# Post-norm residual and next-phase weight prefetch: affine moved to reload, first units split in two stages, Vector order pinned in the down-projection tail

A Trainium2 kernel in Tile, reviewed for correctness before it was run.

## The reference

~~~python
import math
import jax, jax.numpy as jnp
from jax import lax
import numpy as np
D_MODEL = 1024
BATCH = 1
SEQ = 512
DEPTH = 4
N_MIXERS = 3
CHUNK = 64
LN_EPS = 1e-5
RMS_EPS = 1e-6
L2_EPS = 1e-6
DN_ALPHA = (2 * DEPTH) ** 0.25
DN_BETA = (8 * DEPTH) ** -0.25
D_FF = ((8 * D_MODEL + 3 * 256 - 1) // (3 * 256)) * 256
GDN_DK = 128
GDN_DV = 128
GDN_HEADS = D_MODEL // GDN_DK
GDN_KEY = GDN_HEADS * GDN_DK
GDN_VAL = GDN_HEADS * GDN_DV
GDN_CONV = 4
GDN_QKV = 2 * GDN_KEY + GDN_VAL
GDN_IN = GDN_QKV + GDN_VAL + 2 * GDN_HEADS
HGRN_DK = 128
HGRN_HEADS = D_MODEL // HGRN_DK
HGRN_DV = D_MODEL // HGRN_HEADS
HGRN_IN = 4 * D_MODEL
GLA_HEADS = 4
GLA_KEY = D_MODEL // 2
GLA_DK = GLA_KEY // GLA_HEADS
GLA_VAL = D_MODEL
GLA_DV = GLA_VAL // GLA_HEADS
GLA_RANK = 16
GLA_TAU = 16.0
GLA_IN = 2 * GLA_KEY + 2 * GLA_VAL + GLA_RANK
N_GDN = (DEPTH + 2) // 3
N_HGRN = (DEPTH + 1) // 3
N_GLA = DEPTH // 3
kernel_name = "hybrid_gdn_hgrn2_gla_deepnorm"
F32 = jnp.float32
def layer_norm(x, g, b):
    xf = x.astype(F32)
    mu = jnp.mean(xf, -1, keepdims=True)
    var = jnp.mean(jnp.square(xf - mu), -1, keepdims=True)
    return ((xf - mu) * lax.rsqrt(var + LN_EPS) * g + b).astype(x.dtype)
def gated_rms_norm(o, gate, w):
    of = o.astype(F32)
    y = of * lax.rsqrt(jnp.mean(of * of, -1, keepdims=True) + RMS_EPS) * w
    return y * jax.nn.silu(gate.astype(F32))
def l2_normalize(t):
    t = t.astype(F32)
    return t * lax.rsqrt(jnp.sum(t * t, -1, keepdims=True) + L2_EPS)
def causal_depthwise_conv(x, w):
    K, C = w.shape
    return lax.conv_general_dilated(
        x, w[:, None, :].astype(x.dtype), window_strides=(1,), padding=[(K - 1, 0)],
        dimension_numbers=('NWC', 'WIO', 'NWC'), feature_group_count=C)
def to_chunks(t):
    B, T, H = t.shape[:3]
    return jnp.moveaxis(t.reshape(B, T // CHUNK, CHUNK, H, *t.shape[3:]), 3, 1)
def from_chunks(t):
    B, H, N, C, d = t.shape
    return jnp.moveaxis(t, 1, 3).reshape(B, N * C, H, d)
def lead(t):
    return jnp.moveaxis(t, 2, 0)
def chunk_gated_delta_rule(q, k, v, beta, g):
    B, T, H, dk = q.shape
    dv = v.shape[-1]
    q, k, v = to_chunks(q.astype(F32)), to_chunks(k.astype(F32)), to_chunks(v.astype(F32))
    beta, g = to_chunks(beta.astype(F32)), to_chunks(g.astype(F32))
    G = jnp.cumsum(g, axis=-1)
    incl = jnp.tril(jnp.ones((CHUNK, CHUNK), bool))
    strict = jnp.tril(jnp.ones((CHUNK, CHUNK), bool), -1)
    decay = jnp.exp(jnp.where(incl, G[..., :, None] - G[..., None, :], -jnp.inf))
    kb = k * beta[..., None]
    L = jnp.where(strict, jnp.einsum('bhncd,bhnsd->bhncs', kb, k) * decay, 0.0)
    rhs = jnp.concatenate([v * beta[..., None], kb * jnp.exp(G)[..., None]], axis=-1)
    sol = lax.linalg.triangular_solve(L + jnp.eye(CHUNK, dtype=F32), rhs, left_side=True, lower=True)
    u, w = sol[..., :dv], sol[..., dv:]
    a_qk = jnp.einsum('bhncd,bhnsd->bhncs', q, k) * decay
    q_dec = q * jnp.exp(G)[..., None]
    G_last = G[..., -1:]
    k_dec = k * jnp.exp(G_last - G)[..., None]
    g_last = jnp.exp(G_last[..., 0])
    def step(S, inp):
        u_c, w_c, a_c, q_c, k_c, gl_c = inp
        v_new = u_c - jnp.einsum('bhcd,bhde->bhce', w_c, S)
        o_c = jnp.einsum('bhcd,bhde->bhce', q_c, S) + jnp.einsum('bhcs,bhse->bhce', a_c, v_new)
        S = S * gl_c[..., None, None] + jnp.einsum('bhcd,bhce->bhde', k_c, v_new)
        return S, o_c
    S0 = jnp.zeros((B, H, dk, dv), F32)
    _, o = lax.scan(step, S0, (lead(u), lead(w), lead(a_qk), lead(q_dec), lead(k_dec), lead(g_last)))
    return from_chunks(jnp.moveaxis(o, 0, 2))
def chunk_gla(q, k, v, g):
    B, T, H, dk = q.shape
    dv = v.shape[-1]
    q, k, v, g = (to_chunks(t.astype(F32)) for t in (q, k, v, g))
    G = jnp.cumsum(g, axis=-2)
    G_last = G[..., -1:, :]
    q_dec = q * jnp.exp(G)
    k_dec = k * jnp.exp(G_last - G)
    g_last = jnp.exp(G_last)
    incl = jnp.tril(jnp.ones((CHUNK, CHUNK), bool))[..., None]
    def step(S, inp):
        q_c, k_c, v_c, G_c, qd_c, kd_c, gl_c = inp
        rel = jnp.exp(jnp.where(incl, G_c[..., :, None, :] - G_c[..., None, :, :], -jnp.inf))
        a = jnp.einsum('bhcd,bhsd,bhcsd->bhcs', q_c, k_c, rel)
        o_c = jnp.einsum('bhcd,bhde->bhce', qd_c, S) + jnp.einsum('bhcs,bhse->bhce', a, v_c)
        S = S * gl_c[..., 0, :, None] + jnp.einsum('bhcd,bhce->bhde', kd_c, v_c)
        return S, o_c
    S0 = jnp.zeros((B, H, dk, dv), F32)
    xs = (lead(q), lead(k), lead(v), lead(G), lead(q_dec), lead(k_dec), lead(g_last))
    _, o = lax.scan(step, S0, xs)
    return from_chunks(jnp.moveaxis(o, 0, 2))
def gated_deltanet(x, w_in, conv_w, a_log, dt_bias, norm_w, w_out):
    B, T, _ = x.shape
    p = x @ w_in
    qkv, z, b, a = jnp.split(p, [GDN_QKV, GDN_QKV + GDN_VAL, GDN_QKV + GDN_VAL + GDN_HEADS], axis=-1)
    qkv = jax.nn.silu(causal_depthwise_conv(qkv, conv_w))
    q, k, v = jnp.split(qkv, [GDN_KEY, 2 * GDN_KEY], axis=-1)
    q = l2_normalize(q.reshape(B, T, GDN_HEADS, GDN_DK)) * (GDN_DK ** -0.5)
    k = l2_normalize(k.reshape(B, T, GDN_HEADS, GDN_DK))
    v = v.reshape(B, T, GDN_HEADS, GDN_DV)
    beta = jax.nn.sigmoid(b.astype(F32))
    g = -jnp.exp(a_log.astype(F32)) * jax.nn.softplus(a.astype(F32) + dt_bias.astype(F32))
    o = chunk_gated_delta_rule(q, k, v, beta, g)
    o = gated_rms_norm(o, z.reshape(B, T, GDN_HEADS, GDN_DV), norm_w.astype(F32))
    return o.reshape(B, T, GDN_VAL).astype(x.dtype) @ w_out
def hgrn2(x, w_in, lb, norm_w, w_out):
    B, T, _ = x.shape
    q, f, i, r = jnp.split(x @ w_in, 4, axis=-1)
    q = jax.nn.silu(q.astype(F32)).reshape(B, T, HGRN_HEADS, HGRN_DK) * (HGRN_DK ** -0.5)
    log_f = jnp.logaddexp(jnp.log(lb), jnp.log1p(-lb) + jax.nn.log_sigmoid(f.astype(F32)))
    k = -jnp.expm1(log_f)
    shp_k = (B, T, HGRN_HEADS, HGRN_DK)
    o = chunk_gla(q, k.reshape(shp_k), i.reshape(B, T, HGRN_HEADS, HGRN_DV), log_f.reshape(shp_k))
    o = gated_rms_norm(o, r.reshape(B, T, HGRN_HEADS, HGRN_DV), norm_w.astype(F32))
    return o.reshape(B, T, D_MODEL).astype(x.dtype) @ w_out
def gla(x, w_in, w_gk2, b_gk, norm_w, w_out):
    B, T, _ = x.shape
    q, k, v, r, gk = jnp.split(x @ w_in, [GLA_KEY, 2 * GLA_KEY, 2 * GLA_KEY + GLA_VAL, 2 * GLA_KEY + 2 * GLA_VAL], axis=-1)
    g = jax.nn.log_sigmoid((gk @ w_gk2 + b_gk).astype(F32)) / GLA_TAU
    shp_k = (B, T, GLA_HEADS, GLA_DK)
    q = q.astype(F32).reshape(shp_k) * (GLA_DK ** -0.5)
    o = chunk_gla(q, k.reshape(shp_k), v.reshape(B, T, GLA_HEADS, GLA_DV), g.reshape(shp_k))
    o = gated_rms_norm(o, r.reshape(B, T, GLA_HEADS, GLA_DV), norm_w.astype(F32))
    return o.reshape(B, T, GLA_VAL).astype(x.dtype) @ w_out
def swiglu(x, w_in, w_down):
    gate, up = jnp.split(x @ w_in, 2, axis=-1)
    return (jax.nn.silu(gate) * up) @ w_down
def setup_inputs(seed: int = 0) -> dict:
    key = jax.random.key(seed)
    ks = jax.random.split(key, 22)
    nrm = lambda k, shape, s: jax.random.normal(k, shape, F32) * s
    x = jax.random.normal(ks[0], (BATCH, SEQ, D_MODEL), F32)
    gdn_w_in = nrm(ks[1], (N_GDN, D_MODEL, GDN_IN), D_MODEL ** -0.5)
    gdn_conv_w = nrm(ks[2], (N_GDN, GDN_CONV, GDN_QKV), GDN_CONV ** -0.5)
    gdn_a_log = jnp.log(jax.random.uniform(ks[3], (N_GDN, GDN_HEADS), F32, 1.0, 16.0))
    dt = jnp.exp(jax.random.uniform(ks[4], (N_GDN, GDN_HEADS), F32, math.log(1e-3), math.log(1e-1)))
    gdn_dt_bias = dt + jnp.log(-jnp.expm1(-dt))
    gdn_norm_w = 1.0 + nrm(ks[5], (N_GDN, GDN_DV), 0.02)
    gdn_w_out = nrm(ks[6], (N_GDN, GDN_VAL, D_MODEL), GDN_VAL ** -0.5 * DN_BETA)
    hgrn_w_in = nrm(ks[7], (N_HGRN, D_MODEL, HGRN_IN), D_MODEL ** -0.5)
    hgrn_lb_logits = nrm(ks[8], (DEPTH, HGRN_HEADS * HGRN_DK), 0.5)
    hgrn_norm_w = 1.0 + nrm(ks[9], (N_HGRN, HGRN_DV), 0.02)
    hgrn_w_out = nrm(ks[10], (N_HGRN, D_MODEL, D_MODEL), D_MODEL ** -0.5 * DN_BETA)
    gla_w_in = nrm(ks[11], (N_GLA, D_MODEL, GLA_IN), D_MODEL ** -0.5)
    gla_w_gk2 = nrm(ks[12], (N_GLA, GLA_RANK, GLA_KEY), GLA_RANK ** -0.5)
    gla_b_gk = nrm(ks[13], (N_GLA, GLA_KEY), 0.1)
    gla_norm_w = 1.0 + nrm(ks[14], (N_GLA, GLA_DV), 0.02)
    gla_w_out = nrm(ks[15], (N_GLA, GLA_VAL, D_MODEL), GLA_VAL ** -0.5 * DN_BETA)
    mix_ln_g = 1.0 + nrm(ks[16], (DEPTH, D_MODEL), 0.02)
    mix_ln_b = nrm(ks[17], (DEPTH, D_MODEL), 0.02)
    ffn_w_in = nrm(ks[18], (DEPTH, D_MODEL, 2 * D_FF), D_MODEL ** -0.5)
    ffn_w_down = nrm(ks[19], (DEPTH, D_FF, D_MODEL), D_FF ** -0.5 * DN_BETA)
    ffn_ln_g = 1.0 + nrm(ks[20], (DEPTH, D_MODEL), 0.02)
    ffn_ln_b = nrm(ks[21], (DEPTH, D_MODEL), 0.02)
    return {"x": x, "gdn_w_in": gdn_w_in, "gdn_conv_w": gdn_conv_w, "gdn_a_log": gdn_a_log,
            "gdn_dt_bias": gdn_dt_bias, "gdn_norm_w": gdn_norm_w, "gdn_w_out": gdn_w_out,
            "hgrn_w_in": hgrn_w_in, "hgrn_lb_logits": hgrn_lb_logits, "hgrn_norm_w": hgrn_norm_w,
            "hgrn_w_out": hgrn_w_out, "gla_w_in": gla_w_in, "gla_w_gk2": gla_w_gk2, "gla_b_gk": gla_b_gk,
            "gla_norm_w": gla_norm_w, "gla_w_out": gla_w_out, "mix_ln_g": mix_ln_g, "mix_ln_b": mix_ln_b,
            "ffn_w_in": ffn_w_in, "ffn_w_down": ffn_w_down, "ffn_ln_g": ffn_ln_g, "ffn_ln_b": ffn_ln_b}
def reference(x, gdn_w_in, gdn_conv_w, gdn_a_log, gdn_dt_bias, gdn_norm_w, gdn_w_out,
              hgrn_w_in, hgrn_lb_logits, hgrn_norm_w, hgrn_w_out,
              gla_w_in, gla_w_gk2, gla_b_gk, gla_norm_w, gla_w_out,
              mix_ln_g, mix_ln_b, ffn_w_in, ffn_w_down, ffn_ln_g, ffn_ln_b):
    lb_soft = jax.nn.softmax(hgrn_lb_logits.astype(F32), axis=0)
    lb_all = jnp.cumsum(lb_soft, axis=0) - lb_soft[0]
    for i in range(DEPTH):
        kind, j = i % N_MIXERS, i // N_MIXERS
        if kind == 0:
            m = gated_deltanet(x, gdn_w_in[j], gdn_conv_w[j], gdn_a_log[j], gdn_dt_bias[j], gdn_norm_w[j], gdn_w_out[j])
        elif kind == 1:
            m = hgrn2(x, hgrn_w_in[j], lb_all[i], hgrn_norm_w[j], hgrn_w_out[j])
        else:
            m = gla(x, gla_w_in[j], gla_w_gk2[j], gla_b_gk[j], gla_norm_w[j], gla_w_out[j])
        x = layer_norm(DN_ALPHA * x + m, mix_ln_g[i], mix_ln_b[i])
        x = layer_norm(DN_ALPHA * x + swiglu(x, ffn_w_in[i], ffn_w_down[i]), ffn_ln_g[i], ffn_ln_b[i])
    return x
_drawn_inputs = setup_inputs
def setup_inputs(seed=0):
    import zlib
    import numpy as np
    out = dict(_drawn_inputs(seed))
    spreads = {}
    factors = {'gdn_norm_w': 8.0,
     'hgrn_lb_logits': 8.0,
     'hgrn_norm_w': 8.0,
     'gla_w_gk2': 3.57,
     'gla_b_gk': 8.0,
     'gla_norm_w': 8.0}
    for name, (base, spread) in spreads.items():
        noise = np.random.default_rng([zlib.crc32(name.encode()), seed]).standard_normal(out[name].shape)
        drawn = base * np.exp(spread * noise) if base else spread * noise
        out[name] = __import__('jax').numpy.asarray(drawn.astype(out[name].dtype))
    for name, factor in factors.items():
        out[name] = (out[name] * factor).astype(out[name].dtype)
    return out
~~~

## The kernel before

This version passed the check below.

Parts that the change does not touch are left out, as marked.

~~~python
from contextlib import ExitStack
from itertools import chain, repeat
import concourse.bass as bass
import concourse.tile as tile
from concourse import mybir
from concourse._compat import with_exitstack
F32 = mybir.dt.float32
F32R = mybir.dt.float32r
I32 = mybir.dt.int32
U8 = mybir.dt.uint8
AF = mybir.ActivationFunctionType
ALU = mybir.AluOpType
AX = mybir.AxisListType
PSUM = bass.MemoryType.PSUM
P = 128
T = 512
D = 1024
NT = T // P
KD = D // P
DEPTH = 4
DFF = 2816
NF = DFF // P
ALPHA = (2 * DEPTH) ** 0.25
LN_EPS = 1e-5
RMS_EPS = 1e-6
L2_EPS = 1e-6
H = 8
DK = 128
SCALE = DK ** -0.5
GLA_H = 4
GLA_TAU = 16.0
RSQRT_MAGIC = float(0x5F3759DF)
class Net:
    def __init__(self, ctx, tc, a, out):
        self.tc, self.nc, self.a, self.out = tc, tc.nc, a, out
        pool = lambda name, bufs, **kw: ctx.enter_context(tc.tile_pool(name=name, bufs=bufs, **kw))
        self.cp = pool("const", 1)
        self.raw = pool("raw", 2)
        self.wsp = pool("wsplit", 4)
        self.xp = pool("xT", 1)
        self.ar = pool("arena", 1)
        self.col = pool("cols", 2)
        self.mid = pool("mid", 1)
        self.dr = pool("dram", 2, space=bass.MemoryType.DRAM)
        self.acc = pool("acc", 4, space=PSUM)
        self.mx = pool("mx", 4, space=PSUM)
        self.n = 0
        self.deferred, self.late, self.lmask = [], [], None
        self.lo_eng = self.nc.vector
        self.xT = tuple(self.xp.tile([P, KD, T], F32R, name=n) for n in ("xTh", "xTl"))
        self.consts()
    def nm(self, s):
        self.n += 1
        return f"{s}_{self.n}"
    NRES = 8
    BUFS = {"st": 22, "sv": 5, "tr": 3, "on": 4, "vz": 6, "yy": 2}
    def t2(self, tag, shape=(P, 512), dt=F32, s="t"):
        return self.ar.tile(list(shape), dt, tag=tag, name=self.nm(s), bufs=self.BUFS[tag])
    def pair(self, dt=F32, s="yy"):
        return self.t2("yy", (P, 2, 512), dt, s)
    def big(self, dt=F32):
        return self.ar.tile([P, 4, 512], dt, tag="nt", name=self.nm("nt"), bufs=2)
    def small(self, shape, dt=F32, tag=None, s="c", bufs=None):
        kw = {"bufs": bufs} if bufs else {}
        return self.col.tile(list(shape), dt, tag=tag or s, name=self.nm(s), **kw)
    def bank(self, pool, shape, s="ps"):
        return pool.tile(list(shape), F32, tag="b", name=self.nm(s))
    def consts(self):
        nc, cp = self.nc, self.cp
        V, G = nc.vector, nc.gpsimd
        c = lambda shape, dt, name: cp.tile(shape, dt, tag=name, name=name)
# ... lines 72 to 94 left out
    PAIRS = ((1, 0), (2, 1), (3, 2), (2, 0), (3, 0), (3, 1))
    def level_masks(self):
        G = self.nc.gpsimd
        self.lmask = {}
        for b in (1, 4):
            m = P // (4 * b)
# ... lines 101 to 106 left out
            self.lmask[b] = self.cp.tile([P, 6, m, b], U8, tag=f"lm{b}", name=f"lm{b}")
            G.tensor_copy(self.lmask[b], t)
    def rsqrt(self, dst, x, n, key):
        V = self.nc.vector
# ... lines 111 to 117 left out
    def split_w(self, raw, shape, eng=None):
        nc = self.nc
        hi = self.wsp.tile(shape, F32R, tag="hi", name=self.nm("whi"))
        nc.scalar.copy(hi, raw)
        lo = self.wsp.tile(shape, F32R, tag="lo", name=self.nm("wlo"))
        (eng or nc.vector).tensor_tensor(lo, raw, hi.bitcast(F32), ALU.subtract)
        return hi, lo
    def load(self, view, shape):
        raw = self.raw.tile(shape, F32, tag="raw", name=self.nm("wraw"))
        self.nc.sync.dma_start(raw, view)
        return raw
    def funits(self, w, c0, n=2, eng=None):
        raw = self.load(w[:, c0:c0 + n * P].rearrange("(k p) c -> p k c", p=P), [P, KD, n * P])
        for j in range(n):
            yield self.split_w(raw[:, :, j * P:(j + 1) * P], [P, KD, P], eng)
    def narrow(self, view):
        nc = self.nc
        raw = self.mid.tile([P, KD, 16], F32, tag="rawb", name=self.nm("rawb"))
        nc.sync.dma_start(raw, view.rearrange("(k p) c -> p k c", p=P))
        wt = self.t2("sv", (P, KD, 48), F32R, s="wn")
        nc.gpsimd.memset(wt.bitcast(F32), 0.0)
        nc.vector.tensor_copy(wt[:, :, 0:16], raw)
        nc.vector.tensor_tensor(wt[:, :, 32:48], raw, wt[:, :, 0:16].bitcast(F32), ALU.subtract)
        return wt, None
    def proj2(self, w, c0):
        for wt in self.funits(w, c0):
            yield self.proj(wt)
    def mm3(self, out, a, b, start, stop):
        mm = self.nc.tensor.matmul
# ... lines 147 to 149 left out
        mm(out, al, bh, start=False, stop=stop)
    def proj(self, wt, m=P):
        ps = self.bank(self.acc, [P, T], "pj")
        self.proj_cols(ps, wt, slice(0, T), m)
        return ps
    def proj_cols(self, ps, wt, s, m=P):
        (wh, wl), (xh, xl) = wt, self.xT
        if wl is None:
            for k in range(KD):
                for x in (xl, xh):
                    self.nc.tensor.matmul(ps[:m, s], wh[:, k], x[:, k, s], start=k == 0 and x is xl,
                                          stop=k == KD - 1 and x is xh)
            return
        for k in range(KD):
            self.mm3(ps[:m, s], (wh[:, k], wl[:, k]), (xh[:, k, s], xl[:, k, s]), k == 0, k == KD - 1)
    def begin(self, wts):
        yield
        pss = [self.bank(self.acc, [P, T], "pj") for _ in wts]
        for i, (ps, (wt, m)) in enumerate(zip(pss, wts)):
            self.proj_cols(ps, wt, slice(0, 256), m)
            if i < 3:
                yield
        for ps, (wt, m) in zip(pss, wts):
            self.proj_cols(ps, wt, slice(256, 512), m)
        return pss
    def put_xT(self, i, src, e, gb=None):
        nc = self.nc
        xh, xl = self.xT
        ps = self.bank(self.mx, [P, 4, P], "xtp")
        for k in range(4):
            nc.tensor.transpose(ps[:, k], src[:, k * P:(k + 1) * P], self.ident)
        dst = (slice(None), slice(4 * e, 4 * e + 4), slice(i * P, (i + 1) * P))
        if gb is not None:
            t = self.t2("tr", (P, 4, P), s="xt")
            for k in range(4):
                f = 4 * e + k
                fg, fb = gb[:, f:f + 1], gb[:, KD + f:KD + f + 1]
                if k % 2:
                    nc.vector.tensor_scalar(t[:, k], ps[:, k], fg, fb, ALU.mult, ALU.add)
                else:
                    nc.scalar.activation(t[:, k], ps[:, k], AF.Identity, scale=fg, bias=fb)
            ps = t
        nc.scalar.copy(xh[dst], ps)
        done = nc.vector.tensor_tensor(xl[dst], ps, xh[dst].bitcast(F32), ALU.subtract)
        self.xT_done = done.ins
    def get_x(self):
        x = []
        for i in range(NT):
            x.append([self.t2("st", s="x") for _ in range(2)])
            for e in range(2):
                self.nc.sync.dma_start(x[i][e], self.x_dram[i * P:(i + 1) * P, e * 512:(e + 1) * 512])
        return x
    def early(self, unit):
        while self.late:
            self.late.pop(0)()
        return unit()
    def load_x(self):
        self.x_dram = self.a["x"][0]
        x = []
        def load(i):
            x.append([self.t2("st", s="x") for _ in range(2)])
            for e in range(2):
                self.nc.sync.dma_start(x[i][e], self.x_dram[i * P:(i + 1) * P, e * 512:(e + 1) * 512])
        def tr(i):
            for e in range(2):
                self.put_xT(i, x[i][e], e)
        load(0), load(1)
        with self.tc.manual_schedule(engines={mybir.EngineType.PE, mybir.EngineType.Activation}):
            tr(0), tr(1)
            self.late = [lambda: load(2), lambda: load(3)]
            next(self.nxt)
            self.early(int)
            next(self.nxt)
            tr(2)
            next(self.nxt)
            tr(3)
            next(self.nxt)
    def split_w1(self, raw, dst):
        nc = self.nc
        hi, lo = dst
        nc.scalar.copy(hi, raw)
        nc.vector.tensor_tensor(lo, raw, hi.bitcast(F32), ALU.subtract)
        return hi, lo
    def kblocks(self, w, dh, k0, k1, tags=()):
        while k0 < k1:
            n = min(4, k1 - k0)
            raw = self.load(w[k0 * P:(k0 + n) * P, dh * 512:(dh + 1) * 512].rearrange("(k p) c -> p k c", p=P),
                            [P, n, 512])
            for j in range(0, n, 2):
                m = min(2, n - j)
                if tags:
# ... lines 241 to 247 left out
                    for q in range(m):
                        yield k0 + j + q, self.split_w1(raw[:, j + q], dst[2 * q:2 * q + 2])
                    tags = tags[1:]
                    continue
                hi, lo = self.split_w(raw[:, j:j + m], [P, m, 512])
                for q in range(m):
                    yield k0 + j + q, (hi[:, q], lo[:, q])
            k0 += n
    def mm_tok(self, ps, i, kt, wt, start, stop):
        s = slice(i * P, (i + 1) * P)
        self.mm3(ps, (kt[0][:, s], kt[1][:, s]), wt, start, stop)
    def vblock(self, w, c0, dst):
        ps = [self.bank(self.acc, [P, 512], "vp") for _ in range(NT)]
        xh, xl = self.xT
        for k, wt in self.kblocks(w[:, c0:c0 + 512], 0, 0, KD):
# ... lines 263 to 267 left out
            if k % 2:
                yield
    def down_part(self, kt, w, k0, dh, pool, alpha):
        ps = [self.bank(pool, [P, 512], "dn") for _ in range(NT)]
# ... lines 272 to 281 left out
    def down_norm(self, kt, w, k0, pools, alpha, g, b, to_dram, to_out, rtags):
# ... lines 283 to 285 left out
        for v in (g, b):
            for e in range(2):
                t = self.t2("vz", s="lnw")
                nc.gpsimd.dma_start(t, v[e * 512:(e + 1) * 512].partition_broadcast(P))
                lnw.append(t)
        if not to_out:
            gb = self.columns(self.rows([v.rearrange("(k p) -> k p", p=P) for v in (g, b)]), "lngb")
        stats = self.small([P, NT, 2, 6], s="bnst")
        self.down_part(kt, w, k0, 0, pools[0], alpha)
# ... lines 295 to 301 left out
        res = list(self.kblocks(w, 1, k0 + kr, k0 + n, rtags))
        next(self.nxt)
        if to_dram:
            self.x_dram = self.dr.tile([T, D], F32, tag="xd", name=self.nm("xd"))
        def norm(i):
# ... lines 307 to 313 left out
                V.scalar_tensor_tensor(z, rstd, vh, rstd, ALU.mult, ALU.mult)
                V.scalar_tensor_tensor(rstd, z, 1.5, rstd, ALU.add, ALU.mult)
            x = self.x[i]
            if to_out:
                for e in range(2):
                    V.scalar_tensor_tensor(x[e], x[e], mean, lnw[e], ALU.subtract, ALU.mult)
                    V.scalar_tensor_tensor(x[e], x[e], rstd, lnw[2 + e], ALU.mult, ALU.add)
                    store(i, e, self.out[0])
                return
            V.scalar_tensor_tensor(shift, mean, -1.0, rstd, ALU.mult, ALU.mult)
            for e in range(2):
                if i == NT - 1 and e == 0:
                    V.tensor_scalar(x[e], x[e], mean, rstd, ALU.subtract, ALU.mult)
                else:
                    nc.scalar.activation(x[e], x[e], AF.Identity, bias=shift, scale=rstd)
        def store(i, e, dst):
            nc.sync.dma_start(dst[i * P:(i + 1) * P, e * 512:(e + 1) * 512], self.x[i][e])
        def affine(i):
            for e in range(2):
                r = self.x[i][e]
                first = nc.gpsimd.tensor_tensor(r, r, lnw[e], ALU.mult)
                if i == 0:
                    self.tc.add_manual_dep(first.ins, self.xT_done.name, mybir.DependencyInfo(
                        mybir.DependencyClass.Sync, mybir.DependencyReason.DATA), reason="x^T first")
                nc.gpsimd.tensor_tensor(r, r, lnw[2 + e], ALU.add)
                if to_dram:
                    store(i, e, self.x_dram)
        def down(i, k1, k2):
            for k, wt in res[k1:k2]:
                self.mm_tok(ps[i], i, kt[k - k0], wt, k == k0, k == k0 + n - 1)
        def tr(i):
            for e in range(2):
                self.put_xT(i, self.x[i][e], e, gb)
        with self.tc.manual_schedule(engines={mybir.EngineType.PE}):
            for i in range(NT):
                cut = 0 if to_out or i < 2 else i - 1
                down(i, 0, cut)
                if cut:
                    tr(i - 2)
                down(i, cut, None)
                norm(i)
            if not to_out:
                next(self.nxt)
                tr(2)
                next(self.nxt)
                tr(3)
                next(self.nxt)
        if not to_out:
            with self.tc.manual_schedule(engines={mybir.EngineType.Pool}):
                for i in range(NT):
                    affine(i)
    def ffn(self, layer, last):
        nc, a = self.nc, self.a
        w_in, w_dn = a["ffn_w_in"][layer], a["ffn_w_down"][layer]
        kt = []
        gu, uu = (self.funits(w_in, c0, eng=self.lo_eng) for c0 in (0, DFF))
        pss = yield from self.begin([(next(u), P) for u in (gu, gu, uu, uu)])
        def up(f0, f1, pss=None):
            for f in range(f0, f1, 2):
                big = self.big(F32R) if f - f0 < 4 else None
                if pss is None or f > f0:
                    pss = [*self.proj2(w_in, f * P), *self.proj2(w_in, DFF + f * P)]
                for j in range(2):
                    s = self.t2("tr", s="sg")
                    nc.scalar.activation(s, pss[j], AF.Silu)
                    nc.vector.tensor_tensor(s, s, pss[2 + j], ALU.mult)
                    kt.append(self.split_t(s, "vz" if f + j == 11 else "st", big and (big[:, 2 * j], big[:, 2 * j + 1])))
        up(0, 12, pss)
        for dh in range(2):
            self.down_part(kt[:12], w_dn, 0, dh, self.mx, ALPHA)
        up(12, NF)
        self.down_norm(kt[12:], w_dn, 12, (self.mx, self.mx), 1.0, a["ffn_ln_g"][layer], a["ffn_ln_b"][layer],
                       not last, last, ("yy", "sv"))
    def out_proj(self, ys, w, layer):
        def parts():
            for h, y in enumerate(chain(ys, self.flush())):
                hi, lo = self.xT[0][:, h], self.xT[1][:, h]
                self.nc.scalar.copy(hi, y)
                self.nc.vector.tensor_tensor(lo, y, hi.bitcast(F32), ALU.subtract)
                yield hi, lo
        self.x = self.get_x()
        self.down_norm(Lazy(parts(), KD), w, 0, (self.acc, self.mx), ALPHA, self.a["mix_ln_g"][layer],
# ... lines 396 to 401 left out
    def rows(self, views):
        n = sum(v.shape[0] for v in views)
        st = self.mid.tile([n, P], F32, tag="stage", name=self.nm("stage"))
        r = 0
        for v in views:
            self.nc.gpsimd.dma_start(st[r:r + v.shape[0], :], v)
            r += v.shape[0]
        return st
    def columns(self, st, tag):
        n = st.shape[0]
        ps = self.bank(self.mx, [P, n], "stp")
        self.nc.tensor.transpose(ps, st, self.ident[:n, :n])
        t = self.mid.tile([P, n], F32, tag=tag, name=self.nm(tag))
        self.nc.vector.tensor_copy(t, ps)
        return t
    def tok(self, src, dst=None):
        ps = self.bank(self.mx, [P, NT, P], "tp")
        for i in range(NT):
            self.nc.tensor.transpose(ps[:, i], src[:, i * P:(i + 1) * P], self.ident)
        if dst is not None:
            self.nc.scalar.copy(dst, ps)
        return ps
# ... lines 424 to 426 left out
    def finish(self, heads, ss, dv, nw, tag, facs=None):
        nc, V, G = self.nc, self.nc.vector, self.nc.gpsimd
        n = len(heads)
        c = self.small([P, 2, n * NT], s="occ", bufs=2)
        if facs is not None:
            V.scalar_tensor_tensor(c[:, 0], ss, SCALE * SCALE / dv, facs[1], ALU.mult, ALU.mult)
            V.tensor_scalar(c[:, 0], c[:, 0], RMS_EPS, None, ALU.add)
        else:
            V.tensor_scalar(c[:, 0], ss, SCALE * SCALE / dv, RMS_EPS, ALU.mult, ALU.add)
        self.rsqrt(c[:, 1], c[:, 0], n * NT, "o")
        if facs is not None:
            V.scalar_tensor_tensor(c[:, 1], c[:, 1], SCALE, facs[0], ALU.mult, ALU.mult)
        else:
            V.tensor_scalar(c[:, 1], c[:, 1], SCALE, None, ALU.mult)
        todo = [(on, k, e) for k, (ons, gates) in enumerate(heads) for e, on in enumerate(ons)]
        for (on, k, e), eng in zip(todo, (V, G) * 2):
            eng.tensor_tensor(on, on, c[:, 1, k * NT:(k + 1) * NT, None].broadcast_to([P, NT, P]), ALU.mult)
        self.deferred += [(on, nw[e], heads[k][1][e], tag) for on, k, e in todo]
    def flush(self):
        todo, self.deferred = self.deferred, []
        for n, (on, nw, gate, tag) in enumerate(todo):
            pt = self.bank(self.mx, [P, T], "ytp")
# ... lines 449 to 453 left out
            else:
                y = self.t2(tag, s="y")
            gate = gate[0][gate[1]]
            self.nc.vector.scalar_tensor_tensor(y, pt, nw, gate, ALU.mult, ALU.mult)
            yield y
    def gdn(self, layer, j):
        nc, a = self.nc, self.a
        V, S, G, mm = nc.vector, nc.scalar, nc.gpsimd, nc.tensor.matmul
        w = a["gdn_w_in"][j]
        wn = self.narrow(w[:, 4096:4112])
        cw = self.rows([a["gdn_conv_w"][j].rearrange("t (f p) -> (t f) p", p=P), a["gdn_norm_w"][j:j + 1, :]])
        par = self.mid.tile([P, 2, H], F32, tag="par", name=self.nm("par"))
        nc.gpsimd.dma_start(par[:, 0], a["gdn_a_log"][j].partition_broadcast(P))
        nc.gpsimd.dma_start(par[:, 1], a["gdn_dt_bias"][j].partition_broadcast(P))
        qu, ku = (self.funits(w, c0, eng=self.lo_eng) for c0 in (0, 1024))
        pb, *pre = yield from self.begin([(wn, 48), (next(qu), P), (next(qu), P), self.early(lambda: (next(ku), P))])
        pre = [pre[:2], (p for p in [pre[2], None])]
        with self.tc.high_priority():
            ba = self.t2("tr", s="ba")
            ba_copy = S.copy(ba[:48], pb[:48])
            pb = self.bank(self.mx, [P, NT, 48], "bat")
            for i in range(NT):
                nc.tensor.transpose(pb[:, i], ba[:48, i * P:(i + 1) * P], self.ident[:48, :48])
            pt = self.small([P, NT, 16], s="bat", bufs=1)
            V.tensor_copy(pt, pb[:, :, 32:48])
            V.tensor_tensor(pt, pt, pb[:, :, 0:16], ALU.add)
            cw = self.columns(cw, "cw")
            HC = H * NT
            names = ["beta", "y", "n", "e", "s", "s2", "p", "G", "Gl", "dl", "gam", "b2", "irk", "fac"]
            cols = self.mid.tile([P, len(names), HC], F32, tag="gcols", name=self.nm("gcols"))
            C = {nme: cols[:, k] for k, nme in enumerate(names)}
            C |= {"eG": C["s"], "neG": C["s2"], "fac2": C["p"]}
            hv = lambda t: t.rearrange("p (h c) -> p h c", c=NT)
            S.activation(hv(C["beta"]), pt[:, :, 0:8].rearrange("p c h -> p h c"), AF.Exp, scale=-1.0)
            V.tensor_scalar(C["beta"], C["beta"], 1.0, None, ALU.add)
            V.reciprocal(C["beta"], C["beta"])
            bc = lambda t: t[:, :, None].broadcast_to([P, H, NT])
            y, n, e, s, s2, p = (C[k] for k in ("y", "n", "e", "s", "s2", "p"))
            V.tensor_tensor(hv(y), pt[:, :, 8:16].rearrange("p c h -> p h c"), bc(par[:, 1]), ALU.add)
            V.scalar_tensor_tensor(n, y, -1.0, y, ALU.mult, ALU.min)
            S.activation(e, n, AF.Exp)
            with self.tc.issue_after(ba_copy.ins):
                S.activation(par[:, 0], par[:, 0], AF.Exp)
            V.tensor_scalar(s2, e, 2.0, None, ALU.add)
# ... lines 498 to 519 left out
            gr = self.mid.tile([40, T], F32R, tag="grh", name=self.nm("gr"))
# ... lines 521 to 523 left out
        def conv(ps, tile_no, dst, keep=True):
            if not keep:
                src = self.t2("vz", s="raw")
                S.copy(src, ps)
                ps = src
            wc = lambda t: cw[:, t * 24 + tile_no:t * 24 + tile_no + 1]
            S.activation(dst, ps, AF.Copy, scale=wc(3))
            silus()
            for t in (2, 1, 0):
                n = T - 3 + t
                V.scalar_tensor_tensor(dst[:, T - n:], ps[:, :n], wc(t), dst[:, T - n:], ALU.mult, ALU.add)
            pending.append(dst)
        def silus():
            while pending:
# ... lines 538 to 541 left out
        NB = 4
        def decays(b):
            nt4, dms = self.big().rearrange("p h (c t) -> p h c t", t=P), []
            for lh in range(NB):
                h = b * NB + lh
                gb = self.bank(self.mx, [P, T], "gb")
                mm(gb, self.sel[:, h:h + 1].broadcast_to([40, P]), gr, start=True, stop=True)
                dm = self.t2("st", (P, NT, P), s="dm")
                for i in range(NT):
                    V.tensor_scalar(dm[:, i], gb[:, i * P:(i + 1) * P], hv(C["G"])[:, h, i:i + 1], 0.0,
                                    ALU.subtract, ALU.min)
                S.activation(dm, dm, AF.Exp)
                for dst, base in ((nt4[:, lh], -1), (dm, 0)):
                    G.affine_select(out=dst, in_=dm, pattern=[[0, NT], [1, P]], compare_op=ALU.is_ge, fill=0.0,
                                    base=base, channel_multiplier=-1)
                dms.append(dm)
            return nt4, dms
        ahead = decays(0)
        for b in range(H // NB):
# ... lines 561 to 563 left out
            nb2 = self.small([P, NB * NT], s="nb2")
            st = {}
            for h0 in range(b * NB, b * NB + NB, 2):
                qs, ks = [], []
                for n, (lst, c0, t0) in enumerate(((qs, 0, 0), (ks, 1024, 8))):
                    for e, ps in enumerate(pre[n] if h0 == 0 else self.proj2(w, c0 + h0 * P)):
                        ps = ps or self.proj(next(ku))
                        lst.append(self.t2("st", s="qk"))
                        conv(ps, t0 + h0 + e, lst[-1], h0 > 0)
                silus()
                if h0 == NB:
                    ys += self.flush()
                for h in (h0, h0 + 1):
# ... lines 577 to 579 left out
                    for src, dst in ((k, nt), (q, dm)):
# ... lines 581 to 584 left out
                        V.tensor_tensor(dst, pk, dst, ALU.mult)
                    kd = self.t2("st", (P, NT, P), s="kd")
                    for n_src, src in enumerate((k, q)):
                        ptk = self.tok(src)
# ... lines 589 to 594 left out
                        for i in range(NT):
                            junk = self.small([P, P], s="junk", bufs=1)
                            S.activation(junk, ptk[:, i], AF.Square,
                                         accum_out=ss[:, n_src, lh * NT + i:lh * NT + i + 1])
                    st[h] = (k, q, dm, kd)
                bs = slice(h0 * NT, (h0 + 2) * NT)
                ls = slice((h0 - b * NB) * NT, (h0 - b * NB + 2) * NT)
# ... lines 602 to 639 left out
            def steps(h):
                k, q, am, kd = st[h]
                vk, zg = vz[h]
                U = nt4[:, h - b * NB]
# ... lines 644 to 688 left out
    def solve(self, nt):
# ... lines 690 to 696 left out
        U = u[:, :256].rearrange("p (i k) -> p i k", k=16)
# ... lines 698 to 703 left out
        M = m[:, :256].rearrange("p (i k) -> p i k", k=16)
# ... lines 705 to 757 left out
        for q in (0, 2):
# ... lines 759 to 764 left out
            V.tensor_copy(nt[r1, :, r2], pu[r1])
        yield 1
        lo, up = slice(0, 64), slice(64, P)
        for g in range(2):
# ... lines 769 to 773 left out
            if g == 0:
                yield 1
            pw = self.bank(self.mx, [P, hh, 64], "iw")
            for i in range(hh):
                mm(pw[lo, i], y3[up, i], nt[up, g * hh + i, up], start=True, stop=True)
            V.tensor_copy(nt[lo, g * hh:(g + 1) * hh, up], pw[lo])
    def quad(self, b, q, k, pt, am):
# ... lines 781 to 789 left out
        for h in range(2):
# ... lines 791 to 796 left out
            for js, gs in ((slice(1, 4), slice(0, 3)), (slice(2, 4), slice(3, 6, 2)), (slice(3, 4), slice(4, 5))):
                for c in range(2):
                    V.copy_predicated(av[:, c, js], self.lmask[b][:, gs], pm[:, c, gs])
        sx = self.small([P, 384], tag="sx", s="sx", bufs=2).rearrange("p (j n) -> p j n", j=3)[:, :, :n]
        S.copy(sx[:, 2], pv[:, 3])
# ... lines 802 to 809 left out
    def decay_head(self, q, k, f, res):
        nc = self.nc
        V, S, G, mm = nc.vector, nc.scalar, nc.gpsimd, nc.tensor.matmul
        am = self.t2("st", (P, NT, P), s="am")
        qk = self.t2("tr", s="qk")
        V.tensor_tensor(qk, q, k, ALU.mult)
        V.tensor_tensor(q, q, f, ALU.mult)
# ... lines 817 to 821 left out
        for b in (1, 4):
            pt = self.quad(b, q, k, pt, am)
            yield
        for b in (16, 32, 64):
            ps = self.bank(self.mx, [P, NT, P // 2], "sc")
# ... lines 827 to 839 left out
            V.tensor_tensor(pt, pv[:, :, 0], pv[:, :, 1], ALU.mult)
            yield
        kt = self.t2("st", (P, NT, P), s="kt")
        self.tok(k, kt)
        res += [am, pt, kt]
    def decay_chains(self, heads):
# ... lines 846 to 848 left out
        su = [self.bank(self.mx, [P, NT - 1, P], "su") for _ in heads]
        for p, (q, am, pt, kt, v) in zip(su, heads):
            for i in range(NT - 1):
                mm(p[:, i], kt[:, i], v[:, i], start=True, stop=True)
        ob = [self.bank(self.mx, [P, NT, P], "ob") for _ in heads]
        ons, st = [self.t2("on", (P, NT, P), s="on") for _ in heads], [None] * n
        for i in range(NT):
            for e, (q, am, pt, kt, v) in enumerate(heads):
                mm(ob[e][:, i], am[:, i], v[:, i], start=True, stop=i == 0)
                if i > 0:
# ... lines 859 to 861 left out
                    else:
                        V.scalar_tensor_tensor(sn, st[e], pt[:, i - 1:i], su[e][:, i - 1], ALU.mult, ALU.add)
                    st[e] = sn
                    mm(ob[e][:, i], q[:, i * P:(i + 1) * P], sn, start=False, stop=True)
                self.nc.scalar.copy(ons[e][:, i], ob[e][:, i])
                self.head_stats(ons[e][:, i], ss[:, e], i)
        return ons, ss
    def hgrn(self, layer, j):
        nc, a = self.nc, self.a
        V, S = nc.vector, nc.scalar
# ... lines 872 to 875 left out
        c = self.mid.tile([P, 4, H], F32, tag="par", name=self.nm("lbc"))
# ... lines 877 to 880 left out
        V.tensor_tensor(lg, lg, mxv[:, None, :].broadcast_to([P, DEPTH, H]), ALU.subtract)
        S.activation(lg, lg, AF.Exp)
        V.tensor_tensor(sm, lg[:, 0], lg[:, 1], ALU.add)
        for l in range(2, DEPTH):
            V.tensor_tensor(sm, sm, lg[:, l], ALU.add)
        V.reciprocal(mxv, sm)
        V.tensor_tensor(lg, lg, mxv[:, None, :].broadcast_to([P, DEPTH, H]), ALU.mult)
        V.tensor_copy(lb, lg[:, 0])
        for l in range(1, layer + 1):
            V.tensor_tensor(lb, lb, lg[:, l], ALU.add)
        V.tensor_tensor(lb, lb, lg[:, 0], ALU.subtract)
        V.tensor_scalar(oml, lb, -1.0, 1.0, ALU.mult, ALU.add)
        if self.lmask is None:
            self.level_masks()
        fu, qu = (self.funits(w, c0, eng=self.lo_eng) for c0 in (1024, 0))
        pre = yield from self.begin([(next(u), P) for u in (fu, fu, qu, qu)])
        ys = []
        for h0 in range(0, H, 2):
            hd = [[], []]
            for e, pf in enumerate(pre[:2] if h0 == 0 else self.proj2(w, 1024 + h0 * P)):
                h = h0 + e
                f, k = self.t2("sv", s="f"), self.t2("st", s="k")
                S.activation(f, pf, AF.Sigmoid)
                S.activation(k, pf, AF.Sigmoid, scale=-1.0)
                V.tensor_scalar(f, f, oml[:, h:h + 1], lb[:, h:h + 1], ALU.mult, ALU.add)
                V.tensor_scalar(k, k, oml[:, h:h + 1], None, ALU.mult)
                hd[e] += [f, k]
            for e, pq in enumerate(pre[2:] if h0 == 0 else self.proj2(w, h0 * P)):
                q = self.t2("st", s="q")
                S.activation(q, pq, AF.Sigmoid)
                V.tensor_tensor(q, q, pq, ALU.mult)
                hd[e].append(q)
            def heads():
                gens = [self.decay_head(hd[e][2], hd[e][1], hd[e][0], res[e]) for e in range(2)]
                while gens:
                    gens = [g for g in gens if next(g, 0) is None]
                    yield
            def gates():
                for g0 in (h0 - 2, h0):
                    for pr in self.proj2(w, 3072 + g0 * P):
                        zg = self.t2("vz", s="zg")
                        S.activation(zg, pr, AF.Sigmoid)
                        V.tensor_tensor(zg, zg, pr, ALU.mult)
                        zgs.append(zg)
                        yield
                    if g0 < h0:
                        ys.extend(self.flush())
# ... lines 928 to 934 left out
            self.finish([([on], [(zgs, (h0 + e) % 4)]) for e, on in enumerate(ons)], ss.rearrange("p h i -> p (h i)"), P,
                        [cw[:, 32:33]], "st")
        self.out_proj(ys, a["hgrn_w_out"][j], layer)
    def gla(self, layer, j):
        nc, a = self.nc, self.a
        V, S, G, mm = nc.vector, nc.scalar, nc.gpsimd, nc.tensor.matmul
        w = a["gla_w_in"][j]
        cw = self.columns(self.rows([a["gla_b_gk"][j].rearrange("(h p) -> h p", p=P),
                                     a["gla_norm_w"][j].rearrange("(e p) -> e p", p=P)]), "cw")
        wn = self.narrow(w[:, 3072:3088])
        w2f = self.t2("sv", (80, 512), s="w2f")
        G.memset(w2f, 0.0)
        for r in (0, 32, 64):
            nc.sync.dma_start(w2f[r:r + 16], a["gla_w_gk2"][j])
        if self.lmask is None:
            self.level_masks()
        ku, qu = (self.funits(w, c0, eng=self.lo_eng) for c0 in (512, 0))
        pb, *pre = yield from self.begin([(wn, 48), (next(ku), P), (next(ku), P), (next(qu), P)])
        pre = {512: pre[:2], 0: (p or self.proj(next(qu)) for p in (pre[2], None))}
        gf = self.t2("tr", s="gf")
        first = S.copy(gf[:16], pb[32:48])
        with self.tc.issue_after(first.ins):
            w2 = self.mid.tile([80, 512], F32R, tag="grh", name=self.nm("w2"))
            S.copy(w2, w2f)
            V.tensor_tensor(w2[32:48], w2f[32:48], w2[32:48].bitcast(F32), ALU.subtract)
        V.tensor_tensor(gf[:16], gf[:16], pb[:16], ALU.add)
        gk = self.t2("tr", dt=F32R, s="gk")
        G.memset(gk.bitcast(F32), 0.0)
        for r in (0, 32):
            S.copy(gk[r:r + 16], gf[:16])
        V.tensor_tensor(gk[64:80], gf[:16], gk[:16].bitcast(F32), ALU.subtract)
        ys = []
        for h0 in range(0, GLA_H, 2):
            hd = [[], []]
            for e in range(2):
                h = h0 + e
                pz = self.bank(self.mx, [P, T], "pz")
                mm(pz, w2[:, h * P:(h + 1) * P], gk[:80], start=True, stop=True)
                z, f = self.t2("tr", s="z"), self.t2("sv", s="f")
                S.activation(z, pz, AF.Identity, bias=cw[:, h:h + 1])
                V.scalar_tensor_tensor(f, z, -1.0, z, ALU.mult, ALU.min)
# ... lines 976 to 978 left out
                S.activation(f, f, AF.Exp, scale=1.0 / GLA_TAU)
                hd[e].append(f)
            for c0 in (512, 0):
                for e, ps in enumerate(pre[c0] if h0 == 0 else self.proj2(w, c0 + h0 * P)):
                    t = self.t2("st", s="qk")
                    S.copy(t, ps)
                    hd[e].append(t)
            for e in range(2):
                h = h0 + e
                f, k, q = hd[e]
                res = []
                def gates():
                    for g0 in (h0, h0 + 1):
                        for pr in self.proj2(w, 2048 + 2 * g0 * P):
                            zg = self.t2("vz", s="zg")
                            S.activation(zg, pr, AF.Silu)
                            zgs.append(zg)
                            yield
                        if g0 == h0:
                            ys.extend(self.flush())
# ... lines 999 to 1004 left out
                V.tensor_tensor(ss[:, 0], ss[:, 0], ss[:, 1], ALU.add)
                self.finish([(ons, [(zgs, 2 * e), (zgs, 2 * e + 1)])], ss[:, 0], 2 * P, [cw[:, 4:5], cw[:, 5:6]], "st")
        self.out_proj(ys, a["gla_w_out"][j], layer)
class Lazy(list):
# ... lines 1009 to 1012 left out
    def __getitem__(self, i):
        while list.__len__(self) <= i:
            self.append(next(self.items))
        return list.__getitem__(self, i)
def weave(main, fill, every):
    n = 0
    for _ in main:
        n += 1
        if n % every == 0:
            next(fill, None)
    for _ in fill:
        pass
INPUTS = ["x", "gdn_w_in", "gdn_conv_w", "gdn_a_log", "gdn_dt_bias", "gdn_norm_w", "gdn_w_out",
# ... lines 1026 to 1029 left out
def trunk(ctx, tc, a, out, layers=range(DEPTH), ffns=range(DEPTH)):
    net = Net(ctx, tc, a, out)
    phases = []
    for i in layers:
        phases.append((net.gdn, net.hgrn, net.gla)[i % 3](i, i // 3))
        if i in ffns:
            phases.append(net.ffn(i, i == layers[-1]))
    phases.append(repeat(None))
    net.nxt = phases[0]
    net.load_x()
    for ph, net.nxt in zip(phases, phases[1:]):
        for _ in ph:
            pass
    return net
def kernel(**inputs):
    import numpy as np
    import concourse.bacc as bacc
    from concourse.bass_utils import run_bass_kernel_spmd
    nc = bacc.Bacc("TRN2", target_bir_lowering=False, num_devices=1)
    arrays, aps = {}, {}
    for name in INPUTS:
        v = np.ascontiguousarray(inputs[name])
        arrays[f"in_{name}"] = v
        aps[name] = nc.dram_tensor(f"in_{name}", v.shape, mybir.dt.from_np(v.dtype), kind="ExternalInput").ap()
    out = nc.dram_tensor("out_0", (1, T, D), F32, kind="ExternalOutput").ap()
    with tile.TileContext(nc) as tc:
        trunk(tc, aps, out)
    r = run_bass_kernel_spmd(nc, [arrays], core_ids=[0])
    return r.results[0]["out_0"]
~~~

## The change

The change shortens the hand-over between phases. After an FFN, the normalised rows go to DRAM without the LayerNorm gain and bias, and `get_x` applies them on GpSimd when the next mixer reloads its residual. `begin` now takes callables, prepares its last two weight units one per step, and `down_norm` runs those steps after `norm(0)` and `norm(1)`. The Vector engine joins the tensor engine under `manual_schedule`, so weight splits, norms and x^T writes keep the written order.

~~~diff
--- before.py
+++ after.py
@@ -44,9 +44,9 @@
         self.dr = pool("dram", 2, space=bass.MemoryType.DRAM)
         self.acc = pool("acc", 4, space=PSUM)
         self.mx = pool("mx", 4, space=PSUM)
         self.n = 0
-        self.deferred, self.late, self.lmask = [], [], None
+        self.deferred, self.late, self.lmask, self.x_gb = [], [], None, None
         self.lo_eng = self.nc.vector
         self.xT = tuple(self.xp.tile([P, KD, T], F32R, name=n) for n in ("xTh", "xTl"))
         self.consts()
     def nm(self, s):
@@ -161,10 +161,14 @@
                                           stop=k == KD - 1 and x is xh)
             return
         for k in range(KD):
             self.mm3(ps[:m, s], (wh[:, k], wl[:, k]), (xh[:, k, s], xl[:, k, s]), k == 0, k == KD - 1)
-    def begin(self, wts):
+    def begin(self, units):
+        wts = [u() for u in units[:-2]]
         yield
+        for u in units[-2:]:
+            wts.append(u())
+            yield
         pss = [self.bank(self.acc, [P, T], "pj") for _ in wts]
         for i, (ps, (wt, m)) in enumerate(zip(pss, wts)):
             self.proj_cols(ps, wt, slice(0, 256), m)
             if i < 3:
@@ -192,13 +196,20 @@
         nc.scalar.copy(xh[dst], ps)
         done = nc.vector.tensor_tensor(xl[dst], ps, xh[dst].bitcast(F32), ALU.subtract)
         self.xT_done = done.ins
     def get_x(self):
-        x = []
-        for i in range(NT):
-            x.append([self.t2("st", s="x") for _ in range(2)])
-            for e in range(2):
+        G = self.nc.gpsimd
+        x = [[self.t2("st", s="x") for _ in range(2)] for _ in range(NT)]
+        for e in range(2):
+            if self.x_gb:
+                gb = [self.t2("tr", s="lnp") for _ in range(2)]
+                for t, v in zip(gb, self.x_gb):
+                    G.dma_start(t, v[e * 512:(e + 1) * 512].partition_broadcast(P))
+            for i in range(NT):
                 self.nc.sync.dma_start(x[i][e], self.x_dram[i * P:(i + 1) * P, e * 512:(e + 1) * 512])
+                if self.x_gb:
+                    G.tensor_tensor(x[i][e], x[i][e], gb[0], ALU.mult)
+                    G.tensor_tensor(x[i][e], x[i][e], gb[1], ALU.add)
         return x
     def early(self, unit):
         while self.late:
             self.late.pop(0)()
@@ -216,9 +227,10 @@
         load(0), load(1)
         with self.tc.manual_schedule(engines={mybir.EngineType.PE, mybir.EngineType.Activation}):
             tr(0), tr(1)
             self.late = [lambda: load(2), lambda: load(3)]
-            next(self.nxt)
+            for _ in range(3):
+                next(self.nxt)
             self.early(int)
             next(self.nxt)
             tr(2)
             next(self.nxt)
@@ -325,8 +337,10 @@
                 if i == NT - 1 and e == 0:
                     V.tensor_scalar(x[e], x[e], mean, rstd, ALU.subtract, ALU.mult)
                 else:
                     nc.scalar.activation(x[e], x[e], AF.Identity, bias=shift, scale=rstd)
+                if to_dram:
+                    store(i, e, self.x_dram)
         def store(i, e, dst):
             nc.sync.dma_start(dst[i * P:(i + 1) * P, e * 512:(e + 1) * 512], self.x[i][e])
         def affine(i):
             for e in range(2):
@@ -335,40 +349,42 @@
                 if i == 0:
                     self.tc.add_manual_dep(first.ins, self.xT_done.name, mybir.DependencyInfo(
                         mybir.DependencyClass.Sync, mybir.DependencyReason.DATA), reason="x^T first")
                 nc.gpsimd.tensor_tensor(r, r, lnw[2 + e], ALU.add)
-                if to_dram:
-                    store(i, e, self.x_dram)
         def down(i, k1, k2):
             for k, wt in res[k1:k2]:
                 self.mm_tok(ps[i], i, kt[k - k0], wt, k == k0, k == k0 + n - 1)
         def tr(i):
             for e in range(2):
                 self.put_xT(i, self.x[i][e], e, gb)
-        with self.tc.manual_schedule(engines={mybir.EngineType.PE}):
+        with self.tc.manual_schedule(engines={mybir.EngineType.PE, mybir.EngineType.DVE}):
             for i in range(NT):
                 cut = 0 if to_out or i < 2 else i - 1
                 down(i, 0, cut)
                 if cut:
                     tr(i - 2)
                 down(i, cut, None)
                 norm(i)
+                if i < 2:
+                    next(self.nxt)
             if not to_out:
                 next(self.nxt)
                 tr(2)
                 next(self.nxt)
                 tr(3)
                 next(self.nxt)
-        if not to_out:
+        if to_dram:
+            self.x_gb = g, b
+        elif not to_out:
             with self.tc.manual_schedule(engines={mybir.EngineType.Pool}):
                 for i in range(NT):
                     affine(i)
     def ffn(self, layer, last):
         nc, a = self.nc, self.a
         w_in, w_dn = a["ffn_w_in"][layer], a["ffn_w_down"][layer]
         kt = []
         gu, uu = (self.funits(w_in, c0, eng=self.lo_eng) for c0 in (0, DFF))
-        pss = yield from self.begin([(next(u), P) for u in (gu, gu, uu, uu)])
+        pss = yield from self.begin([lambda u=u: (next(u), P) for u in (gu, gu, uu, uu)])
         def up(f0, f1, pss=None):
             for f in range(f0, f1, 2):
                 big = self.big(F32R) if f - f0 < 4 else None
                 if pss is None or f > f0:
@@ -465,9 +481,10 @@
         par = self.mid.tile([P, 2, H], F32, tag="par", name=self.nm("par"))
         nc.gpsimd.dma_start(par[:, 0], a["gdn_a_log"][j].partition_broadcast(P))
         nc.gpsimd.dma_start(par[:, 1], a["gdn_dt_bias"][j].partition_broadcast(P))
         qu, ku = (self.funits(w, c0, eng=self.lo_eng) for c0 in (0, 1024))
-        pb, *pre = yield from self.begin([(wn, 48), (next(qu), P), (next(qu), P), self.early(lambda: (next(ku), P))])
+        pb, *pre = yield from self.begin([lambda: (wn, 48), lambda: (next(qu), P), lambda: (next(qu), P),
+                                           lambda: self.early(lambda: (next(ku), P))])
         pre = [pre[:2], (p for p in [pre[2], None])]
         with self.tc.high_priority():
             ba = self.t2("tr", s="ba")
             ba_copy = S.copy(ba[:48], pb[:48])
@@ -892,9 +909,9 @@
         V.tensor_scalar(oml, lb, -1.0, 1.0, ALU.mult, ALU.add)
         if self.lmask is None:
             self.level_masks()
         fu, qu = (self.funits(w, c0, eng=self.lo_eng) for c0 in (1024, 0))
-        pre = yield from self.begin([(next(u), P) for u in (fu, fu, qu, qu)])
+        pre = yield from self.begin([lambda u=u: (next(u), P) for u in (fu, fu, qu, qu)])
         ys = []
         for h0 in range(0, H, 2):
             hd = [[], []]
             for e, pf in enumerate(pre[:2] if h0 == 0 else self.proj2(w, 1024 + h0 * P)):
@@ -948,9 +965,9 @@
             nc.sync.dma_start(w2f[r:r + 16], a["gla_w_gk2"][j])
         if self.lmask is None:
             self.level_masks()
         ku, qu = (self.funits(w, c0, eng=self.lo_eng) for c0 in (512, 0))
-        pb, *pre = yield from self.begin([(wn, 48), (next(ku), P), (next(ku), P), (next(qu), P)])
+        pb, *pre = yield from self.begin([lambda: (wn, 48), *(lambda u=u: (next(u), P) for u in (ku, ku, qu))])
         pre = {512: pre[:2], 0: (p or self.proj(next(qu)) for p in (pre[2], None))}
         gf = self.t2("tr", s="gf")
         first = S.copy(gf[:16], pb[32:48])
         with self.tc.issue_after(first.ins):
~~~

## The check

The check is the build for the chip, then a run in the instruction-level simulator with its race detector on. The run must end, and the outputs must be finite and agree with the reference within bounds. The ways it can end:

A. it passes
B. a data race: two accesses to the same memory (SBUF, PSUM or DRAM) that nothing orders, a PSUM bank conflict among them
C. a semaphore race: a wait that different increments can meet, or an increment or clear that is not ordered with a wait and can change what the wait sees
D. deadlock or hang: instructions wait on each other for ever, whether the build finds the cycle, the simulator stops, or the run times out
E. NaN or inf turns up in an output or on the way
F. wrong values: finite, but they differ from the reference by more than the check allows
G. a read of memory that was never written or still holds another tile's data, or an access out of bounds
H. the build refuses the kernel: no space, an operand or instruction that the hardware rules do not allow, or a check of the builder such as low-precision accumulation
I. the chip stops the program with an error

## The review, before the run

**Generator steps.** `begin` now yields 1 + 2 + 3 = 6 times. `down_norm` advances it once after `res`, twice under `if i < 2`, and three times around `tr(2)` and `tr(3)`, which is 6. `load_x` does 3 + 1 + 1 + 1 = 6. The first `proj_cols` over columns 0..255 therefore still follows `tr(0)` and `tr(1)`. The first two token tiles are in xT when it reads them, and no early step touches xT. The last layer advances `repeat(None)`, which is harmless. The lambdas bind `u=u`, and units run in list order, so both generators are consumed as before. In `load_x` the third step runs `self.early`, so `load(2)` and `load(3)` are traced before `tr(2)`.

**Values.** `x_dram` now holds (x-mean)*rstd. `get_x` multiplies by `gb[0]` and adds `gb[1]` for the matching half `e`. `x_gb` is None for layer 0, whose residual is the raw input. After each FFN that writes DRAM it is that FFN's `g, b`, and it is read only in the next `out_proj`. xT still gets the affine from the `gb` columns in `put_xT`. The mix norm still runs `affine` in SBUF, which the FFN residual needs. The arithmetic matches the reference.

**DRAM ordering.** `store(i, e, self.x_dram)` follows the ACT or DVE write of `x[e]`. In this path nothing writes x afterwards. The reload reads a tracked DRAM tile. Safe.

**Slots in `get_x`.** The eight x tiles are in `st`, as before. `lnp` takes two of three `tr` slots for e=0. For e=1 it uses the third plus one released after the four e=0 affine pairs. Those pairs depend only on reloads, so there is no cycle. Later `tr` users are the `xt` tiles, which come after. `lnw` is still loaded into `vz` when `to_dram` holds and is then unread, which is waste only.

**Vector order.** The order is norm(0), lo of unit 3, norm(1), lo of unit 4, tr(0), norm(2), tr(1), norm(3), tr(2), tr(3). PE runs down(0), down(1), part of down(2), tr(0), the rest, part of down(3), tr(1), the rest. Each Vector step needs only earlier PE steps. `xtp` banks reuse those freed by norm(0) and norm(1). The `stp` bank of the hgrn or gla `columns` call is traced outside the block, as it already was for PE. The norm scalars are released by ACT, which is not pinned.

**Least trusted place: the four `hi`/`lo` slots of `wsp`.** Units 3 and 4 now sit inside the pinned Vector stream. If `res` still holds a slot that one of them needs, that slot is freed only by the end of down(3). PE reaches that point after tr(1), which needs norm(1), and norm(1) is queued behind the lo of unit 3. That would be a build-time cycle.

An hgrn or FFN successor needs four slots; gdn and gla need three, because `wn` is in `sv`. The FFN passes `("yy", "sv")`, which takes four k-blocks out of `wsp`. If `kr` leaves four resident blocks, all four slots are free. If `NRES = 8` means eight resident blocks, two slots stay occupied and the build deadlocks. The line that sets `kr` is not shown.

Two things lean towards enough room. Placing the units at `i < 2` only makes sense if slots are free there. Keeping a fifth `sv` for `wn` also shows the tags were sized for prefetch. This is not closed by a visible line.

**Raw loads.** Two raw slots suffice. All resident splits are traced before the pinned block and do not depend on it. Each pair of units taken from one `funits` generator shares one raw tile.

**Races, uninitialised reads, space.** No new pools or semaphores are added. All accesses go through tracked tiles, and every new tile is written in full before it is read.

Chances: A 55, B 2, C 1, D 35, E 1, F 2, G 1, H 2, I 1.

Forecast: A

## The result

The version deadlocked.

~~~text
DeadlockException: Deadlock detected!
Tile rawb_2429_16210 (needed by I-16211, InstDMACopy from kernel.py::136) is waiting for a slot of tag 'rawb' of pool 'mid' (bufs=1); all of that tag's slots are held by rawb_1732_11446.
Tile stage_913_5856 (needed by I-5857, InstDMACopy from kernel.py::423) is waiting for a slot of tag 'stage' of pool 'mid' (bufs=1); all of that tag's slots are held by stage_873_5630.
Tile whi_610_3479 (needed by I-3480, InstTensorCopy from kernel.py::121) is waiting for a slot of tag 'hi' of pool 'wsplit' (bufs=4); all of that tag's slots are held by whi_599_3418, whi_601_3422, whi_604_3428, whi_606_3432.
Tile wraw_648_3988 (needed by I-3989, InstDMACopy from kernel.py::127) is waiting for a slot of tag 'raw' of pool 'raw' (bufs=2); all of that tag's slots are held by wraw_609_3477, wraw_641_3928.
Tile dn_591_3400 (needed by I-3589, InstMatmult from kernel.py::148) is waiting for a slot of tag 'b' of pool 'mx' (bufs=4); all of that tag's slots are held by dn_589_3398, dn_590_3399, xtp_615_3529, xtp_617_3541.
If the tiles on a line above must be live at the same time, raise bufs= for their tag or give some of them another tag.
  line 1072, in kernel: with tile.TileContext(nc) as tc:
~~~

## The repair

A later version passed the same check. Against the failing version:

~~~diff
--- before.py
+++ after.py
@@ -350,19 +350,19 @@
                     self.tc.add_manual_dep(first.ins, self.xT_done.name, mybir.DependencyInfo(
                         mybir.DependencyClass.Sync, mybir.DependencyReason.DATA), reason="x^T first")
                 nc.gpsimd.tensor_tensor(r, r, lnw[2 + e], ALU.add)
         def down(i, k1, k2):
             for k, wt in res[k1:k2]:
                 self.mm_tok(ps[i], i, kt[k - k0], wt, k == k0, k == k0 + n - 1)
         def tr(i):
             for e in range(2):
                 self.put_xT(i, self.x[i][e], e, gb)
-        with self.tc.manual_schedule(engines={mybir.EngineType.PE, mybir.EngineType.DVE}):
+        with self.tc.manual_schedule(engines={mybir.EngineType.PE}):
             for i in range(NT):
                 cut = 0 if to_out or i < 2 else i - 1
                 down(i, 0, cut)
                 if cut:
                     tr(i - 2)
                 down(i, cut, None)
                 norm(i)
                 if i < 2:
                     next(self.nxt)
~~~

## Why

**The fault.** `with self.tc.manual_schedule(engines={mybir.EngineType.PE, mybir.EngineType.DVE}):` fixes the Vector order as well. The new `if i < 2:` / `next(self.nxt)` puts weight splits of the next phase into that order. One of them cannot get its slot until a later part of the same block has run.

**Placing the tiles, in code order.** Numbers run through tiles and instructions alike.
- `dn_589_3398`, `dn_590_3399` and `dn_591_3400` are consecutive banks of `down_norm`'s second half.
- 3401 to 3415 fit one raw load (2), five tiles (5) and four `split_w1` calls (8): four resident k-blocks outside `wsp`.
- `whi_599_3418` and `whi_601_3422` are four numbers apart, as two successive `split_w` calls are. With two k-blocks each they make eight resident blocks, matching `NRES = 8`.
- `whi_604_3428` follows after a raw load, then `whi_606_3432`. No `rows` or `columns` work lies between, so this is `begin`'s `units[:-2]` with an FFN as the next phase. All four `hi` slots are now taken.
- `whi_610_3479`, behind `wraw_609_3477`, is the third unit. It is split after `norm(0)`, and I-3480 is its `nc.scalar.copy(hi, raw)`. Its `lo` subtract on Vector is I-3482.
- `xtp_615_3529` and `xtp_617_3541` are twelve apart, which is one `put_xT` with `gb`. They are `tr(0)`.
- I-3589 is the first matmul of `down(3)`. With three matmuls per `mm3` and eight blocks, 3483 to 3528 leaves 15 numbers for `norm(1)`, and 3553 to 3588 leaves 15 for `norm(2)`. `dn_591` is therefore `ps[3]`, and 589 and 590 are `ps[1]` and `ps[2]`.

**The cycle.**
1. I-3480 waits for a `hi` slot. `whi_599` and `whi_601` are last read in the second part of `down(3)`. `whi_604` and `whi_606` are read later still, by `proj_cols`.
2. Vector's pinned order stops at I-3482, which needs `whi_610`. `norm(1)`, the Vector part of `tr(0)` and `norm(2)` stand behind it.
3. So `dn_589`, `dn_590`, `xtp_615` and `xtp_617` are never drained, and they fill all four `mx` banks.
4. PE, also pinned, stops at I-3589, because `ps[3]` takes its bank only at its first write.
5. `down(3)` never runs, and step 1 never ends.

The `raw`, `stage` and `rawb` lines concern waiters with later numbers. `wraw_609` is held because I-3480 has not read it. The other two fit work of later phases running ahead until it meets the same stop; the message does not trace them further.

**The repair.** Its only changed line takes `DVE` out of `manual_schedule`. Vector may then run `norm(1)`, `tr(0)` and `norm(2)` while I-3482 waits. The banks drain, `down(3)` runs, and its end frees `whi_599` and `whi_601`. The shortage of `hi` slots remains, but it is now a delay and not a cycle. This is a cure, since the repaired version passed the whole check.

The early `next(self.nxt)` calls, the callables in `begin`, `x_gb`, the affine in `get_x` and the moved `store` all stay in the passing version. The `next` calls, with the staged `begin` whose splits they run, are half of the conflict but harmless without the pinning. The other changes play no part in the cycle shown.

**Not settled.** The layer is not counted out. The stretch from 3436 to 3476, which holds `down(0)` and `norm(0)`, has two numbers more than the count for the other norms would give, unexplained by the lines shown. Whether keeping DVE pinned with more `wsp` buffers would build, or would fit in SBUF, is not run.

## On a chip

The build found the cycle, so no program reached a chip. If the same orders and slot waits were fixed in a program it would be expected to hang, since the Trainium skill, page "TensorE: Matmul & The Clock Gate", gives ScalarE and VectorE strict FIFO queues; this is inferred and not run.

## The review in hindsight

The review named the cause but chose another letter. It wrote that unit 3's slot "is freed only by the end of down(3)" and that `norm(1)` "is queued behind the lo of unit 3". It also gave the deciding condition: eight resident blocks leave two slots occupied. The `kr` line and the tags that `out_proj` passes, which settle this, are left out above.

The step that went wrong is "Placing the units at `i < 2` only makes sense if slots are free there." That takes the arrangement as proof that it works. The visible code showed otherwise. In the version before the change every unit of `begin` was prepared at the first `next(self.nxt)`, ahead of the block. With Vector unpinned, a split could wait out `down(3)` without closing a cycle, so early placement did not by itself require a free slot. The visible `NRES = 8` also pointed to the bad case.

Two details were off. "Each Vector step needs only earlier PE steps" left out the `lo` subtracts listed in that same order. "`xtp` banks reuse those freed by norm(0) and norm(1)" overlooked that `ps[3]` takes its bank only at its first write. `tr(0)` could thus take the unused fourth bank, and PE stopped at `down(3)`'s first matmul, before `tr(1)`.

## What to carry to other kernels

When a change pins another engine's order, list every instruction in that order with the pool slots that its output and its inputs need, and find the last reader of each tile holding those slots. If every holder of a needed slot has a reader that cannot run until something behind that instruction in the pinned order has run, the build deadlocks. Prefetch that merely waits on a free-running engine can close a cycle once the engine is pinned. Count PSUM banks by first write, since a bank listed early may be given late.
